# A change to a kernel

A Trainium2 kernel in raw Bass. Each change is traced through the code before it is run; then its result is given, and at the end why.

## The inputs

From the reference program:

~~~python
D_MODEL = 1024
BATCH = 1
SEQ = 512
DEPTH = 2
HEAD_DIM = 64
EPS = 1e-6
N_BRANCH = 3
CONV_WIDTH = D_MODEL
CONV_KERNEL = 31
RET_HEADS = 4
RET_QK_DIM = D_MODEL // RET_HEADS
RET_V_DIM = 2 * RET_QK_DIM
RET_CHUNK = 128
RET_THETA = 10000.0
ATTN_HEADS = D_MODEL // HEAD_DIM
ATTN_KV_HEADS = 4
ATTN_WINDOW = 128
ATTN_BLOCK = 128
ROPE_THETA = 500000.0
ROPE_DIM = HEAD_DIM // 4
IN_SPLITS = (
    2 * CONV_WIDTH,
    CONV_WIDTH,
    RET_HEADS * RET_QK_DIM,
    RET_HEADS * RET_QK_DIM,
    RET_HEADS * RET_V_DIM,
    RET_HEADS * RET_V_DIM,
    ATTN_HEADS * HEAD_DIM,
    ATTN_KV_HEADS * HEAD_DIM,
    ATTN_KV_HEADS * HEAD_DIM,
    ATTN_HEADS * HEAD_DIM,
    N_BRANCH * D_MODEL,
)
IN_WIDTH = sum(IN_SPLITS)
DEPTH_2 = 1
CHUNK = 64
GM_BLOCK = 128
GM_GROUP_DIM = 128
GM_WIDTH = D_MODEL
GM_GROUPS = GM_WIDTH // GM_GROUP_DIM
HG_DK = 128
HG_DV = 128
HG_HEADS = D_MODEL // 128
HG_KWIDTH = HG_HEADS * HG_DK
HG_WIDTH = HG_HEADS * HG_DV
HG_CHUNK = 16
def setup_inputs(seed=0):
    out = dict(first_inputs(seed))
    for name, value in second_inputs(seed + 1).items():
        if name != "x":
            out[name + "_2"] = value
    return out
def setup_inputs(seed=0):
    import zlib
    import numpy as np
    out = dict(_drawn_inputs(seed))
    spreads = {}
    factors = {'conv_b': 3.066,
     'conv_ln_g': 5.144,
     'conv_ln_b': 5.909,
     'q_norm_g': 8.0,
     'k_norm_g': 8.0,
     'attn_sink': 8.0}
    for name, (base, spread) in spreads.items():
        noise = np.random.default_rng([zlib.crc32(name.encode()), seed]).standard_normal(out[name].shape)
        drawn = base * np.exp(spread * noise) if base else spread * noise
        out[name] = __import__('jax').numpy.asarray(drawn.astype(out[name].dtype))
    for name, factor in factors.items():
        out[name] = (out[name] * factor).astype(out[name].dtype)
    return out
~~~

## The kernel

This version passes the check below. Parts that the changes do not touch are left out, as marked.

~~~python
import concourse.bass as bass
from concourse import mybir
from contextlib import ExitStack
P = 128
T = 512
PRIMED = 1
D = 1024
NT = D // P
DEPTH = 2
TAPS = 31
PAD = TAPS // 2
VW = T + 2 * PAD
# ... lines 13 to 18 left out
LN_EPS = 1e-5
LAYER_GROUPS = 39
LAYER_USES = 43
GLU, QKV0, RET, RET3, ATT, ATT_OUT, CONV_GATE, CONV_OUT, RET_GATE, W_OUT = (
    (0, 0), (4, 4), (6, 6), (18, 21), (21, 25), (25, 29), (29, 33), (31, 35), (35, 39), (37, 41))
BLOCK_G = DEPTH * LAYER_GROUPS
BLOCK_U = DEPTH * LAYER_USES
HG, GM_V, HG_OUT, GM_U, GM_OUT, MIX_OUT, PLE = (0, 8, 10, 14, 16, 20, 22)
N_SLABS = 4 * BLOCK_G + 4 * 22 + 2 + 8 + 2 * 22 + 8 * 3
C_NORM, C_CB, C_CG, C_CLB = 0, 8, 16, 24
C_DW = 32
C_BG = C_DW + 8 * TAPS
C_QG, C_KG = C_BG + 24, C_BG + 25
C_SINK = C_BG + 26
C_RD = C_SINK + 16
NVEC = C_RD + 8
B_LN0, B_IN, B_GM, B_LB, B_OG, B_LN1, B_LN2, B_PLE = 0, 16, 80, 96, 112, 120, 136, 152
NVEC2 = 160
U_SIZE = 14208
U_A, U_B, U_C, U_VT, U_SG, U_T, U_VF, U_DT = 0, 2048, 4096, 6144, 8192, 10240, 12288, 13312
def build(nc, ins, out, xsave):
    f32, f32r, i16, i32 = mybir.dt.float32, mybir.dt.float32r, mybir.dt.int16, mybir.dt.int32
    A = mybir.ActivationFunctionType
    O = mybir.AluOpType
    AX = mybir.AxisListType.X
    ctx = ExitStack()
    with ctx:
        def sb(name, shape, dt=f32):
            return ctx.enter_context(nc.sbuf_tensor(name, shape, dt))
        raw = sb("raw", [P, 2, NT * P])
        whi = sb("whi", [P, 4, NT * P], f32r)
        wlo = sb("wlo", [P, 4, NT * P], f32r)
        hhi = sb("hhi", [P, NT, T], f32r)
        hlo = sb("hlo", [P, NT, T], f32r)
        zhi = sb("zhi", [P, NT, T], f32r)
        zlo = sb("zlo", [P, NT, T], f32r)
        cv = sb("cv", [P, NT, VW])
        yr = sb("yr", [P, NT, T])
        tab = sb("tab", [P, 2, T])
        amask = sb("amask", [P, 3 * P])
        ident = sb("ident", [P, P])
        ones = sb("ones", [P, P])
        blk64 = sb("blk64", [P, P])
        rot = sb("rot", [P, P])
# ... lines 63 to 75 stand in the diff
        DT = U[:, U_DT:U_DT + 896]
        RS = U[:, U_DT:U_DT + T]
        KA, KP = tiles(U_A, 2), U[:, U_A + 1024:U_A + 1536]
# ... lines 79 to 86 stand in the diff
        KE, QD, VFH, SMK = (U[:, n * T:(n + 1) * T] for n in (8, 9, 10, 13))
        KT, VTK = tiles(11 * T, 4, P), tiles(12 * T, 4, P)
        VB = tiles(14 * T, 2, 1024)
        SS = tiles(18 * T, 16, P)
        OH, OSQ, HT = (U[:, n * T:(n + 1) * T] for n in (22, 23, 24))
        VG = XC = tiles(0, 8)
        MG2 = PL = tiles(U_C, 8)
        SGB = tiles(U_SG, 4)
        GW = U[:, U_SG + 1024:U_SG + 2048].rearrange("p (a b) -> p a b", a=NT)
        GB = U[:, U_T + 1024:U_T + 2048].rearrange("p (a b) -> p a b", a=NT)
        VNT = tiles(U_VF, 2)
# ... lines 98 to 105 stand in the diff
        raw_in = [sem(f"raw_in{i}") for i in range(2)]
        hi_done, lo_done, slab_done = sem("hi_done"), sem("lo_done"), sem("slab_done")
        evac = [sem(f"evac{b}") for b in range(4)]
        const_in, x_in, x_out, tab_in, vec_in = (sem(n) for n in ("const_in", "x_in", "x_out", "tab_in", "vec_in"))
        gm_in, gb_in, p_in, out_done = (sem(n) for n in ("gm_in", "gb_in", "p_in", "out_done"))
        consts, passed = sem("consts"), sem("passed")
        sq_ready, sq_used, rstd = sem("sq_ready"), sem("sq_used"), sem("rstd")
        ln_mean, ln_cent, pre_ready = sem("ln_mean"), sem("ln_cent"), sem("pre_ready")
        h_ready, z_ready = sem("h_ready"), sem("z_ready")
        layer_done, out_ready = sem("layer_done"), sem("out_ready")
        lg_ready, dt_arg, dt_ready, roped = sem("lg_ready"), sem("dt_arg"), sem("dt_ready"), sem("roped")
        vt_done, vt_ready, score_done, st_ready = (sem(n) for n in ("vt_done", "vt_ready", "score_done", "st_ready"))
        pv_done, o_ready = sem("pv_done"), sem("o_ready")
        osum, omean, ocent, osq, ossq, ovar, orstd = (sem(n) for n in (
            "osum", "omean", "ocent", "osq", "ossq", "ovar", "orstd"))
        a_sq, a_ssq, a_rs, a_kn, a_rot, a_rope = (sem(n) for n in (
            "a_sq", "a_ssq", "a_rs", "a_kn", "a_rot", "a_rope"))
        kv_copied, s_done, m_ready, p_exp, p_ready = (sem(n) for n in (
            "kv_copied", "s_done", "m_ready", "p_exp", "p_ready"))
        t_done, t_ready, ao_done, ao_read = (sem(n) for n in ("t_done", "t_ready", "ao_done", "ao_read"))
        csum, cmean, cssq, cvar, crstd, cn, cs = (sem(n) for n in (
            "csum", "cmean", "cssq", "cvar", "crstd", "cn", "cs"))
        lb_arg, lb_exp, lb_ready, dec_ready = (sem(n) for n in ("lb_arg", "lb_exp", "lb_ready", "dec_ready"))
        f_ready, lf_ready, scan_done, gap_ready, eb_ready, gap_exp, ke_ready, qd_ready = (sem(n) for n in (
            "f_ready", "lf_ready", "scan_done", "gap_ready", "eb_ready", "gap_exp", "ke_ready", "qd_ready"))
        hg_t, hg_tr, hg_sc, hg_sel, vb_ready, hg_p, hg_up, hg_inter = (sem(n) for n in (
            "hg_t", "hg_tr", "hg_sc", "hg_sel", "vb_ready", "hg_p", "hg_up", "hg_inter"))
        hg_osq, hg_var, hg_rstd = sem("hg_osq"), sem("hg_var"), sem("hg_rstd")
        vn_ready, vn_t, vnt_ready, gm_done, gm_read = (sem(n) for n in (
            "vn_ready", "vn_t", "vnt_ready", "gm_done", "gm_read"))
        sg_used = sem("sg_used")
        block = ctx.enter_context(nc.Block())
        def apart(eng):
            eng.sem_inc(passed, 1)
        @block.sync
        def _(sp):
            W = ins["slabs"]
            for s in range(2):
                sp.dma_start(raw[:, s, :], W[s]).then_inc(raw_in[s], 16)
            with sp.Fori(1, N_SLABS // 2) as g:
                for s in range(2):
                    sp.wait_ge(lo_done, g * 2 + (s - 1))
                    sp.dma_start(raw[:, s, :], W[g * 2 + s]).then_inc(raw_in[s], 16)
            for i in range(NT):
# ... lines 150 to 171 left out
        def _(pe):
# ... lines 173 to 176 left out
            def gemm(G, k, outs, first=None):
                pe.wait_ge(lo_done, G * 4 + (k + 1))
                for bank, uses, terms in outs:
                    pe.wait_ge(evac[bank], uses + PRIMED)
                    for n, (r, hi, lo) in enumerate(terms):
# ... lines 182 to 185 left out
                        o = gem[:, bank, :]
                        pe.matmul(o, wh, hi, start=(n == 0), stop=False)
                        pe.matmul(o, wh, lo, start=False, stop=False)
                        mm = pe.matmul(o, wl, hi, start=False, stop=(n == len(terms) - 1))
                mm.then_inc(slab_done, 1)
            def full(G, k, uses, hi, lo, n=NT, first=None, k0=0):
                gemm(G, k, [(k % 4, uses + (k - k0) // 4, [(r, hi[:, r, :], lo[:, r, :]) for r in range(n)])], first)
# ... lines 193 to 199 left out
            def layer(L):
# ... lines 201 to 218 left out
                def turn(hd, v):
                    pe.wait_ge(vt_ready, L * 18 + hd * 4 + max(v - 1, 0) + PRIMED)
                    for tb in range(4):
                        mm = pe.transpose(xp[:, 2 + v % 2, tb * P:(tb + 1) * P],
                                          VF[:, v % 2, tb * P:(tb + 1) * P], ident[:, :])
                    mm.then_inc(vt_done, 1)
                def scores(hd, j):
# ... lines 226 to 231 left out
                    for r in range(2):
                        mm = pe.matmul(xp[:, 2 + j % 2, :], QK[:, 2 + r, j * P:(j + 1) * P], QK[:, r, :],
                                       start=(r == 0), stop=(r == 1))
                    mm.then_inc(score_done, 1)
                def pv(hd, v):
                    if v == 0:
                        pe.wait_ge(st_ready, L * 16 + hd * 4 + 4)
                    for j in range(4):
                        mm = pe.matmul(xp[:, v, :], VT[:, j, v * P:(v + 1) * P], ST[:, j, :],
                                       start=(j == 0), stop=(j == 3))
                    mm.then_inc(pv_done, 1)
# ... lines 243 to 275 left out
                    for k in range(4, 8):
                        hslab(Gn, k, un)
                        if k > 4:
                            pe.wait_ge(evac[(k - 1) % 4], un + 2 + PRIMED)
                            turn(hd + 1, k - 5)
                    pe.wait_ge(evac[3], un + 2 + PRIMED)
                    turn(hd + 1, 3)
                    ret_out(G + 3, u + 3, hd)
                G, u = g0 + RET3[0], u0 + RET3[1]
                gates(G, u, 3)
                hslab(G + 1, 0, u + 1)
                mean(3)
                hslab(G + 1, 1, u + 1)
                hslab(G + 1, 2, u + 1)
                var(3)
                hslab(G + 1, 3, u + 1)
                for v in range(2):
                    pe.wait_ge(evac[2 + v], u + 2 + PRIMED)
                    for tb in range(4):
                        mm = pe.transpose(xp[:, 2 + v, tb * P:(tb + 1) * P],
                                          VF[:, v, tb * P:(tb + 1) * P], ident[:, :])
                    mm.then_inc(vt_done, 1)
                ret_out(G + 2, u + 2, 3)
                def a_norm(n):
                    pe.wait_ge(a_sq, L * 10 + n + 1)
                    pe.matmul(xp[:, 0, :], blk64[:, :], TT[:, 0, :], start=True, stop=True).then_inc(a_ssq, 1)
                def a_turn(n, src):
                    pe.wait_ge(a_kn, L * 10 + n + 1)
                    pe.matmul(xp[:, 1, :], rot[:, :], src, start=True, stop=True).then_inc(a_rot, 1)
                a_norm(0)
                a_turn(0, KA[:, 0, :])
                a_norm(1)
                a_turn(1, KA[:, 1, :])
                with pe.Fori(0, 2) as pr:
                    G, u = g0 + (pr * 2 + ATT[0]), u0 + (pr * 2 + ATT[1])
                    qn, bn = pr * 4 + 2, L * 64 + pr * 32
                    hslab(G, 0, u)
                    hslab(G, 1, u)
                    a_norm(qn)
                    for m in range(3):
                        hslab(G, m + 2, u)
                        a_turn(qn + m, QR[:, m, :])
                        a_norm(qn + (m + 1))
                    hslab(G, 5, u)
# ... lines 320 to 333 stand in the diff
                        n = b % 4
                        pe.wait_ge(p_ready, bn + (b + 1))
                        if b:
# ... lines 337 to 343 stand in the diff
                        pe.wait_ge(t_ready, bn + (b + 1))
                        if n == 0 and b:
                            pe.wait_ge(ao_read, (L * 16 + pr * 8) + b // 4)
                        lo, hi = max(n - 1, 0), min(n + 2, 4)
                        for j in range(lo, hi):
                            c = j - n + 1
                            mm = pe.matmul(xp[hf * 64:hf * 64 + 64, 3, n * P:(n + 1) * P],
                                           VP[:, j, hf * 64:hf * 64 + 64], PT[:, b % 2, c * P:(c + 1) * P],
                                           start=(j == lo), stop=(j == hi - 1))
# ... lines 353 to 361 stand in the diff
                        if b:
                            a_pv(b - 1)
                    a_pv(31)
                def branch_out(G, u, first=None):
                    hslab(G, 0, u)
                    zslab(G, 1, u, first)
                    hslab(G, 2, u)
                    zslab(G, 3, u)
                G, u = g0 + ATT_OUT[0], u0 + ATT_OUT[1]
                branch_out(G, u, (z_ready, L * 40 + 16 + PRIMED))
                pe.wait_ge(csum, L + 1)
                pe.matmul(xp[:, 0, :], ones[:, :], TT[:, 0, :], start=True, stop=True).then_inc(cmean, 1)
                with pe.Fori(1, 4) as it:
                    branch_out(G + it, u + it)
                pe.wait_ge(cssq, L + 1)
                pe.matmul(xp[:, 1, :], ones[:, :], TT[:, 0, :], start=True, stop=True).then_inc(cvar, 1)
                with pe.Fori(0, 2) as it:
                    for k in range(4):
                        hslab(g0 + (it + CONV_GATE[0]), k, u0 + (it + CONV_GATE[1]))
                with pe.Fori(0, 4) as it:
                    branch_out(g0 + (it + CONV_OUT[0]), u0 + (it + CONV_OUT[1]), (z_ready, L * 40 + 24 + PRIMED))
                with pe.Fori(0, 2) as it:
                    for k in range(4):
                        hslab(g0 + (it + RET_GATE[0]), k, u0 + (it + RET_GATE[1]))
                with pe.Fori(0, 2) as it:
                    for k in range(4):
                        zslab(g0 + (it + W_OUT[0]), k, u0 + (it + W_OUT[1]), (z_ready, L * 40 + 32 + PRIMED) if k == 0 else None)
            with pe.Fori(0, DEPTH) as L:
                layer(L)
            def ln_stats(n, src, ready):
                for i in range(NT):
                    ready(i)
                    mm = pe.matmul(xp[:, 0, :], ones[:, :], src(i), start=(i == 0), stop=(i == NT - 1))
                mm.then_inc(ln_mean, 1)
            def ln_squares(n):
                for i in range(NT):
                    pe.wait_ge(sq_ready, 8 * (DEPTH + n) + i + 1)
                    pe.matmul(xp[:, 1, :], ones[:, :], TT[:, i % 2, :], start=(i == 0),
                              stop=(i == NT - 1)).then_inc(sq_used, 1)
            pe.wait_ge(layer_done, DEPTH + PRIMED)
            ln_stats(0, lambda i: XN[:, i, :], lambda i: None)
            ln_squares(0)
            G, u = BLOCK_G + HG, BLOCK_U + HG
            for k in range(4):
                hslab(G, k, u, (h_ready, 8 * DEPTH) if k == 0 else None)
            def head_products(p, slab):
                pe.wait_ge(ke_ready, p * 2 + 2 + PRIMED)
                pe.wait_ge(evac[1], BLOCK_U + 1 + p + PRIMED)
                for n, src in enumerate((KE, VFH)):
                    for tb in range(4):
                        mm = pe.transpose(xp[:, n, tb * P:(tb + 1) * P], src[:, tb * P:(tb + 1) * P], ident[:, :])
                    mm.then_inc(hg_t, 1)
                pe.wait_ge(qd_ready, p + 1 + PRIMED)
                pe.wait_ge(hg_rstd, p + PRIMED)
                for tb in range(4):
                    c = slice(tb * P, (tb + 1) * P)
                    mm = pe.matmul(xp[:, 2, c], KD[:, c], QD[:, c], start=True, stop=True)
                mm.then_inc(hg_sc, 1)
# ... lines 420 to 425 left out
                def states(tb):
# ... lines 427 to 429 left out
                    for n in range(2):
                        mm = pe.matmul(xp[:, n, :], KT[:, tb, :], VB[:, tb % 2, n * T:(n + 1) * T], start=True, stop=True)
                    mm.then_inc(hg_p, 1)
                def inter(tb):
                    pe.wait_ge(hg_up, p * 4 + (tb + 1))
                    for c in range(8):
                        at = tb * P + c * CHUNK16
                        mm = pe.matmul(xp[:, 3, at:at + CHUNK16], SS[:, (tb * 8 + c) % 16, :], QD[:, at:at + CHUNK16],
                                       start=False, stop=(tb == 3 and c == 7), skip_group_check=True)
                    mm.then_inc(hg_inter, 1)
# ... lines 440 to 471 left out
            def spatial(i):
# ... lines 473 to 475 left out
                for tb in range(4):
                    mm = pe.matmul(xp[:, 2 + i % 2, tb * P:(tb + 1) * P], VNT[:, i % 2, tb * P:(tb + 1) * P],
                                   GW[:, i, :], start=True, stop=True)
                mm.then_inc(gm_done, 1)
            for i in range(NT):
                hslab(BLOCK_G + GM_U, i, BLOCK_U + GM_U)
                pe.wait_ge(vn_ready, i + 1)
                for tb in range(4):
                    mm = pe.transpose(xp[:, i % 2, tb * P:(tb + 1) * P], VG[:, i, tb * P:(tb + 1) * P], ident[:, :])
                mm.then_inc(vn_t, 1)
# ... lines 486 to 516 left out
        def _(act):
# ... lines 518 to 521 left out
            for n, (dst, name) in enumerate(((ident, "ident"), (blk64, "blk64"), (rot, "rot"), (amask, "amask"),
# ... lines 523 to 534 left out
            def read(k, dst, func, bias=0.0, scale=1.0, bank=None):
                b = k % 4 if bank is None else bank
                act.activation(dst, gem[:, b, :], func, bias=bias, scale=scale).then_inc(evac[b], 1)
            def inv_sqrt(dst, src, n, eps, count):
                act.activation(dst, src, A.Ln, bias=eps, scale=1.0 / n)
                act.drain()
                act.activation(dst, dst, A.Exp, scale=-0.5).then_inc(count, 1)
            for k in range(3):
                high(0, k, False)
            def layer(L):
# ... lines 545 to 563 left out
                act.activation(NEGLG, vec[:, C_RD:C_RD + 8], A.Exp).then_inc(lg_ready, 1)
# ... lines 565 to 571 left out
                def qk_tick(G, k):
                    tick(G, k)
                    read(k, QK[:, k, :], A.Copy, scale=(1.0 if k < 2 else 1.0 / 16))
# ... lines 575 to 584 left out
                def gates(G, hd):
                    act.wait_ge(dt_arg, L * 4 + hd + 1)
                    act.activation(DT, DT, A.Exp).then_inc(dt_ready, 1)
# ... lines 588 to 614 left out
                    for k in range(4):
                        high(G + 3, k + 3)
                G = g0 + RET3[0]
                gates(G, 3)
                act.wait_ge(roped, L * 8 + 8)
                act.dma_start(tab[:, :, :], ins["tab_att"]).then_inc(tab_in, 16)
                for k in range(2):
                    tick(G + 1, k)
                    read(k, KA[:, k, :], A.Copy)
                squares(3)
                tick(G + 1, 2)
                read(2, VF[:, 0, :], A.Copy)
                act.wait_ge(ovar, L * 4 + 4)
                inv_sqrt(RS, xp[:, 1, :], T, EPS, orstd)
                tick(G + 1, 3)
                read(3, VF[:, 1, :], A.Copy)
                for v in range(2):
                    act.wait_ge(vt_done, L * 18 + 16 + v + 1)
                    act.activation(VTA[:, :, v * P:(v + 1) * P],
                                   xp[:, 2 + v, :].rearrange("p (a b) -> p a b", a=4), A.Copy)\
                        .then_inc(vt_ready, 1)
                for k in range(4):
                    high(G + 2, k + 3)
                def a_inv(n):
                    act.wait_ge(a_ssq, L * 10 + n + 1)
                    inv_sqrt(RS, xp[:, 0, :], 64, EPS, a_rs)
                act.wait_ge(z_ready, L * 40 + 16 + PRIMED)
                for m in range(2):
                    a_inv(m)
                with act.Fori(0, 2) as pr:
                    G, u = g0 + (pr * 2 + ATT[0]), u0 + (pr * 2 + ATT[1])
                    qn = pr * 4 + 2
                    bn = L * 64 + pr * 32
                    for k in range(4):
                        tick(G, k)
                        read(k, QR[:, k, :], A.Copy)
                        if k:
                            a_inv(qn + (k - 1))
                    for m in range(2):
                        tick(G, 4 + m)
                        read(m, SG[:, m, :], A.Silu)
                        if m == 0:
                            a_inv(qn + 3)
                    def exps(b):
# ... lines 659 to 668 stand in the diff
                            .then_inc(p_exp, 1)
                    def turned_p(b):
                        n = b % 4
                        lo, hi = max(1 - n, 0) * P, min(5 - n, 3) * P
# ... lines 673 to 685 stand in the diff
                    with act.Fori(0, 4) as it:
                        G, u = g0 + (it + ph[0]), u0 + (it + ph[1])
                        for k in range(4):
                            tick(G, k)
                            if k % 2 == 0:
                                act.wait_ge(evac[k + 1], u + PRIMED)
                                read(k, SG[:, k // 2, :], A.Sigmoid, bias=vec[:, bass.ds(it * 2 + (base + k // 2), 1)])
                def merged(use):
                    act.wait_ge(evac[1], u0 + use + PRIMED)
                    act.wait_ge(evac[3], u0 + use + PRIMED)
                gate_ticks(ATT_OUT, C_BG + 16)
                act.wait_ge(cvar, L + 1)
                inv_sqrt(RS, xp[:, 1, :], D, EPS, crstd)
                merged(CONV_GATE[1])
                with act.Fori(0, 2) as it:
                    for k in range(4):
                        tick(g0 + (it + CONV_GATE[0]), k)
                        i = it * 4 + k
                        act.wait_ge(z_ready, L * 40 + 24 + it * 4 + PRIMED)
                        read(k, SG[:, k, :], A.Silu)
                        act.wait_ge(cn, L * 8 + i + 1)
                        act.activation(TT[:, 2 + k % 2, :], TT[:, k % 2, :], A.Silu,
                                       bias=vec[:, bass.ds(i + C_CLB, 1)], scale=vec[:, bass.ds(i + C_CG, 1)])\
                            .then_inc(cs, 1)
                act.wait_ge(z_ready, L * 40 + 32 + PRIMED)
                gate_ticks(CONV_OUT, C_BG)
                merged(RET_GATE[1])
                with act.Fori(0, 2) as it:
                    for k in range(4):
                        tick(g0 + (it + RET_GATE[0]), k)
                        act.wait_ge(z_ready, L * 40 + 32 + it * 4 + PRIMED)
                        read(k, SG[:, k, :], A.Sigmoid, bias=vec[:, bass.ds(it * 4 + (C_BG + 8 + k), 1)])
                with act.Fori(0, 2) as it:
                    for k in range(4):
                        high(g0 + (it + W_OUT[0]), k + 3)
                act.wait_ge(layer_done, L + 1 + PRIMED)
                act.dma_start(xsave[L + 1], XN).then_inc(x_out, 16)
            with act.Fori(0, DEPTH) as L:
                layer(L)
            act.dma_start(tab[:, :, :], ins["tab_hg"]).then_inc(tab_in, 16)
            def col(c, i):
                return vec2[:, c + i:c + i + 1] if isinstance(i, int) else vec2[:, bass.ds(i + c, 1)]
            def ln_squares(n, src):
                for i in range(NT):
# ... lines 730 to 736 left out
            act.activation(LBT, LBT, A.Exp).then_inc(lb_exp, 1)
            f_n = B_IN + 24
            def el_f(G, hd):
                tick(G, 0)
                act.wait_ge(ke_ready, hd * 2 + PRIMED)
                act.activation(F1, gem[:, 0, :], A.Sigmoid, bias=col(f_n, hd))
                nbf = NBF[:, hd:hd + 1] if isinstance(hd, int) else NBF[:, bass.ds(hd, 1)]
                read(0, F2, A.Sigmoid, bias=nbf, scale=-1.0)
                act.wait_ge(f_ready, hd + 1)
                act.activation(BC, F1, A.Ln).then_inc(lf_ready, 1)
            def el_i(G, hd):
                tick(G, 1)
                read(1, VFH, A.Identity, bias=col(B_IN + 32, hd))
            def el_exp(hd):
                act.wait_ge(scan_done, hd + 1)
                act.activation(EB, BC, A.Exp)
                act.activation(ENB, BC, A.Exp, scale=-1.0).then_inc(eb_ready, 1)
                act.wait_ge(gap_ready, hd + 1)
                act.activation(E3, F1, A.Exp).then_inc(gap_exp, 1)
            def el_q(G, hd):
                tick(G, 2)
                act.wait_ge(qd_ready, hd + PRIMED)
                read(2, QS, A.Silu, bias=col(B_IN + 16, hd))
            def el_g(G, hd):
                tick(G, 3)
                dst = cv[:, hd, 0:T]
                read(3, dst, A.Silu, bias=col(B_IN + 40, hd))
# ... lines 764 to 794 left out
            for k in range(8):
# ... lines 796 to 800 left out
                read(k, VG[:, k, :], A.Gelu_apprx_tanh, bias=col(B_IN + 8, k))
# ... lines 802 to 804 left out
            def gates2(G, u, base):
                for k in range(4):
                    tick(G, k)
                    if k % 2 == 0:
                        act.wait_ge(evac[k + 1], u + PRIMED)
                        read(k, SGB[:, k // 2, :], A.Sigmoid, bias=base(k // 2))
# ... lines 811 to 819 left out
            for i in range(NT):
                tick(BLOCK_G + GM_U, i)
                read(i, cv[:, i, 0:T], A.Gelu_apprx_tanh, bias=col(B_IN, i))
# ... lines 823 to 841 left out
            for k in range(2, 10):
                tick(Gp, k)
                act.wait_ge(sg_used, max(k - 2 - 3, 0) + PRIMED)
                read(k, SGB[:, k % 4, :], A.Sigmoid, bias=col(B_PLE, k - 2))
# ... lines 846 to 866 left out
        def _(dve):
            tt, ts, stt = dve.tensor_tensor, dve.tensor_scalar, dve.scalar_tensor_tensor
# ... lines 869 to 875 left out
            def split(hi, lo, src, count):
                dve.tensor_copy(hi, src)
                dve.drain()
                tt(lo, src, hi.bitcast(f32), O.subtract).then_inc(count, 1)
            def layer(L):
# ... lines 881 to 890 left out
                with dve.Fori(0, 4) as it:
                    G, u = g0 + (it + GLU[0]), u0 + (it + GLU[1])
                    for k in (1, 3):
                        product(G, k)
                        dve.wait_ge(evac[k - 1], u + 1 + PRIMED)
                        tt(cv[:, it * 2 + k // 2, PAD:PAD + T], gem[:, k, :], SG[:, k // 2, :], O.mult)\
                            .then_inc(evac[k], 1)
                dve.memset(yr[:, :, :], 0.0)
                def conv(i):
# ... lines 900 to 903 left out
                    for n in range(TAPS):
                        a, v = TT[:, n % 2, :], cv[:, i, n:n + T]
                        if n < 2:
                            ts(a, v, DW[:, n:n + 1], None, O.mult)
# ... lines 908 to 914 left out
                def decay_arg(hd):
# ... lines 916 to 918 left out
                    ts(U[:, U_T:U_T + 896], dist[:, :], fwd, -1.0, O.mult, O.mult)
# ... lines 920 to 945 left out
                    tt(TT[:, 2, :], TT[:, 2, :], TT[:, 3, :], O.add).then_inc(count, 1)
                def center(hd):
                    dve.wait_ge(omean, L * 4 + hd + 1)
                    for v in range(4):
                        stt(OT[:, v, :], xp[:, 0, :], -1.0 / T, OT[:, v, :], O.mult, O.add).then_inc(ocent, 1)
                def gated(hd):
                    dve.drain()
                    dve.wait_ge(orstd, L * 4 + hd + 1)
                    for v in range(4):
                        tt(OT[:, v, :], OT[:, v, :], RS, O.mult)
                    dve.drain()
                    for v in range(4):
                        tt(OT[:, v, :], OT[:, v, :], SG[:, v, :], O.mult)
                    dve.drain()
                    for v in range(4):
                        split(zhi[:, v, :], zlo[:, v, :], OT[:, v, :], z_ready)
                def add_out(G, u):
                    for k in range(4):
                        product(G, k)
                        for j in range(2):
                            b, i = (2 * k + j) % 4, 2 * k + j
                            tt(yr[:, i, :], gem[:, b, :], yr[:, i, :], O.add).then_inc(evac[b], 1)
                G, u = g0 + QKV0[0], u0 + QKV0[1]
                dve.drain()
                dve.wait_ge(lg_ready, L + 1)
                dve.wait_ge(tab_in, L * 32 + 16)
                rope(G, u, 0)
                dve.drain()
                rope(G, u, 1)
                dve.drain()
                with dve.Fori(0, 3) as hd:
                    G, u = g0 + (hd * 4 + RET[0]), u0 + (hd * 5 + RET[1])
                    decay_arg(hd)
                    mask_scores(hd)
                    dve.drain()
                    conv(hd * 2)
                    sum4(OT, o_ready, L * 16 + hd * 4 + 4, osum)
                    center(hd)
                    dve.drain()
                    rope(G + 1, u + 1, 0)
                    dve.drain()
                    sum4(ST, osq, L * 16 + hd * 4 + 4, ossq)
                    dve.drain()
# ... lines 989 to 996 stand in the diff
                decay_arg(3)
                mask_scores(3)
                dve.drain()
                conv(6)
                sum4(OT, o_ready, L * 16 + 16, osum)
                center(3)
                dve.drain()
                sum4(ST, osq, L * 16 + 16, ossq)
                gated(3)
                add_out(G + 2, u + 2)
                def square(x, ready=None, n=0):
                    dve.drain()
                    if ready is not None:
                        dve.wait_ge(ready, n)
                    tt(TT[:, 0, :], x, x, O.mult).then_inc(a_sq, 1)
                def a_norm_rope(n, x, gcol, then):
                    dve.wait_ge(a_rs, L * 10 + n + 1)
                    stt(x, x, gcol, RS, O.mult, O.mult).then_inc(a_kn, 1)
                    then()
                    dve.drain()
                    tt(TT[:, 1, :], x, tab[:, 0, :], O.mult)
                    dve.wait_ge(a_rot, L * 10 + n + 1)
                    tt(TT[:, 2, :], xp[:, 1, :], tab[:, 1, :], O.mult)
                    dve.drain()
                    tt(x, TT[:, 1, :], TT[:, 2, :], O.add).then_inc(a_rope, 1)
                square(KA[:, 0, :], evac[0], u + 2 + PRIMED)
                dve.wait_ge(tab_in, L * 32 + 32)
                dve.wait_ge(evac[1], u + 2 + PRIMED)
                a_norm_rope(0, KA[:, 0, :], vec[:, C_KG:C_KG + 1], lambda: square(KA[:, 1, :]))
                a_norm_rope(1, KA[:, 1, :], vec[:, C_KG:C_KG + 1], lambda: None)
                dve.drain()
                dve.wait_ge(vt_ready, L * 18 + 18 + PRIMED)
                apart(dve)
                with dve.Fori(0, 2) as pr:
                    G, u = g0 + (pr * 2 + ATT[0]), u0 + (pr * 2 + ATT[1])
                    qn, bn = pr * 4 + 2, L * 64 + pr * 32
                    dve.tensor_copy(KP, KA[:, pr, :])
                    dve.tensor_copy(SK, vec[:, bass.ds(pr * 8 + C_SINK, 8)])
                    dve.tensor_copy(VP, VTA[:, :, bass.ds(pr * P, P)]).then_inc(kv_copied, 1)
                    dve.drain()
                    ts(NSK, SK, -1.0, None, O.mult)
                    def square_q(k):
                        square(QR[:, k, :], evac[k], u + 1 + PRIMED)
                    square_q(0)
                    for k in range(4):
                        a_norm_rope(qn + k, QR[:, k, :], vec[:, C_QG:C_QG + 1],
# ... lines 1043 to 1060 stand in the diff
                        dve.drain()
                        dve.reciprocal(REC[:, r:r + 1], DEN[:, r:r + 1])
                        dve.drain()
                        ts(PB[:, r, lo:hi], PB[:, r, lo:hi], REC[:, r:r + 1], None, O.mult).then_inc(p_ready, 1)
                    def head_out(q):
                        m, hf = q // 2, q % 2
                        dve.wait_ge(ao_done, L * 16 + pr * 8 + (q + 1))
                        if q % 2 == 0:
                            dve.wait_ge(evac[m], u + 2 + PRIMED)
                        rows = slice(hf * 64, hf * 64 + 64)
                        tt(ZT[rows, m % 2, :], xp[rows, 3, :], SG[rows, m, :], O.mult).then_inc(ao_read, 1)
                        if hf:
# ... lines 1073 to 1082 stand in the diff
                    dve.drain()
                conv(7)
                y = [cv[:, i, PAD:PAD + T] for i in range(NT)]
                def sum8(get, acc):
                    tt(acc, get(0), get(1), O.add)
                    for i in range(2, NT):
                        dve.drain()
                        last = tt(acc, acc, get(i), O.add)
                    return last
                G, u = g0 + ATT_OUT[0], u0 + ATT_OUT[1]
                sum8(lambda i: y[i], TT[:, 0, :]).then_inc(csum, 1)
                def merge_first(it):
                    for k in (1, 3):
                        product(G + it, k)
                        dve.wait_ge(evac[k - 1], u + it + 1 + PRIMED)
                        tt(MG[:, it * 2 + k // 2, :], gem[:, k, :], SG[:, k // 2, :], O.mult)\
                            .then_inc(evac[k], 1)
                merge_first(0)
                dve.wait_ge(cmean, L + 1)
                for i in range(NT):
                    stt(y[i], xp[:, 0, :], -1.0 / D, y[i], O.mult, O.add)
                dve.drain()
                tt(TT[:, 0, :], y[0], y[0], O.mult)
                for i in range(1, NT):
                    tt(TT[:, 1 + i % 2, :], y[i], y[i], O.mult)
                    dve.drain()
                    last = tt(TT[:, 0, :], TT[:, 0, :], TT[:, 1 + i % 2, :], O.add)
                last.then_inc(cssq, 1)
                with dve.Fori(1, 4) as it:
                    merge_first(it)
                dve.wait_ge(crstd, L + 1)
                apart(dve)
                with dve.Fori(0, 2) as it:
                    for k in range(4):
                        i = it * 4 + k
                        tt(TT[:, k % 2, :], cv[:, i, PAD:PAD + T], RS, O.mult).then_inc(cn, 1)
                        product(g0 + (it + CONV_GATE[0]), k)
                        dve.wait_ge(evac[k], u0 + (it + CONV_GATE[1] + 1) + PRIMED)
                        dve.wait_ge(cs, L * 8 + i + 1)
                        tt(TT[:, 2 + k % 2, :], TT[:, 2 + k % 2, :], SG[:, k, :], O.mult)
                        dve.drain()
                        split(zhi[:, i, :], zlo[:, i, :], TT[:, 2 + k % 2, :], z_ready)
                        dve.drain()
                with dve.Fori(0, 4) as it:
                    for k in (1, 3):
# ... lines 1128 to 1130 left out
                        tt(TT[:, k // 2, :], gem[:, k, :], SG[:, k // 2, :], O.mult).then_inc(evac[k], 1)
# ... lines 1132 to 1146 left out
                with dve.Fori(0, 2) as it:
                    for k in range(4):
                        i = it * 4 + k
                        product(g0 + (it + W_OUT[0]), k)
                        tt(XN[:, i, :], gem[:, k, :], XN[:, i, :], O.add).then_inc(evac[k], 1)
# ... lines 1152 to 1162 left out
            def ln_scale(n, src, dst, gcol, each):
                dve.wait_ge(rstd, DEPTH + n + 1)
                for i in range(NT):
                    tt(src(i), src(i), RS, O.mult)
                    dve.drain()
                    each(i, ts(dst(i), src(i), col(gcol, i), col(gcol + NT, i), O.mult, O.add))
# ... lines 1169 to 1173 left out
            ts(NBF, vec2[:, B_IN + 24:B_IN + 32], -1.0, None, O.mult)
# ... lines 1175 to 1183 left out
            dve.reciprocal(OML, OML)
# ... lines 1185 to 1187 left out
            ts(OML, LB, -1.0, 1.0, O.mult, O.add).then_inc(lb_ready, 1)
# ... lines 1189 to 1194 left out
            def el_f(hd):
                dve.wait_ge(evac[0], BU + 1 + hd + PRIMED)
                ts(F1, F1, lcol(OML, hd), lcol(LB, hd), O.mult, O.add).then_inc(f_ready, 1)
# ... lines 1198 to 1221 left out
            def head_start(p):
                dve.drain()
                dve.tensor_copy(DECS, chunks(EB)[:, :, CHUNK16 - 1]).then_inc(dec_ready, 1)
# ... lines 1225 to 1234 left out
            def update(tb, p):
# ... lines 1236 to 1238 left out
                for c in range(8):
                    m = tb * 8 + c
                    last = stt(SS[:, (m + 1) % 16, :], SS[:, m % 16, :], DECS[:, m:m + 1],
# ... lines 1242 to 1280 left out
            def merge(G, u, tile, first):
                for k in (1, 3):
# ... lines 1283 to 1285 left out
                    if first:
                        tt(m, gem[:, k, :], SGB[:, k // 2, :], O.mult).then_inc(evac[k], 1)
                    else:
                        tt(TT[:, k // 2, :], gem[:, k, :], SGB[:, k // 2, :], O.mult).then_inc(evac[k], 1)
# ... lines 1290 to 1319 left out
            with dve.Fori(0, 2) as it:
                for k in range(4):
                    i = it * 4 + k
                    product(BLOCK_G + (it + MIX_OUT), k)
                    stt(XC[:, i, :], yr[:, i, :], ALPHA, gem[:, k, :], O.mult, O.add).then_inc(evac[k], 1)
# ... lines 1325 to 1338 left out
            for n in FF_GROUPS:
                with dve.Fori(0, n // 2) as it:
                    G, u = Gp + (it + (2 + m0 // 4)), up + (it + (4 + m0 // 4))
                    for k in (3, 5):
# ... lines 1343 to 1345 left out
                        tt(TT[:, j, :], gem[:, k % 4, :], SGB[:, j, :], O.mult).then_inc(evac[k % 4], 1)
# ... lines 1347 to 1350 left out
                with dve.Fori(0, 2) as it:
                    for k in range(2, 6):
                        product(Gp + (it + (2 + m0 // 4)), k)
                        y = cv[:, it * 4 + (k - 2), 0:T]
                        tt(y, gem[:, k % 4, :], y, O.add).then_inc(evac[k % 4], 1)
# ... lines 1356 to 1363 left out
def kernel(**inputs):
# ... lines 1365 to 1370 left out
    def put(tiles):
        slabs.append(tiles.reshape(tiles.shape[0], P, NT * P))
# ... lines 1373 to 1475 left out
    amask = np.zeros((P, 3 * P), f)
    amask[:, 0:P] = np.where(col >= part, f(0), bad)
    amask[:, 2 * P:] = np.where(col <= part, f(0), bad)
# ... lines 1479 to 1482 left out
    arrays = {
# ... lines 1484 to 1488 left out
        "ident": np.eye(P, dtype=f), "blk64": (part // 64 == col // 64).astype(f), "rot": rot, "amask": amask,
# ... lines 1490 to 1501 left out
~~~

## The check

Each version is built for the chip and then run in the instruction-level simulator with its race detector on. The run must end, and the outputs must be finite and agree with the reference within bounds. A version can fail by a data race, a semaphore race, a deadlock, NaN or inf, wrong values, a read of memory that it has not written, or a refusal by the build. The simulator fills memory that was never written with NaN and refuses most reads of bytes that still belong to an earlier tile.

## Change 1, to the kernel above

~~~diff
--- before.py
+++ after.py
@@ -63,13 +63,15 @@
         vec = sb("vec", [P, NVEC])
         vec2 = sb("vec2", [P, NVEC2])
         dist = sb("dist", [P, 896], i16)
-        sm = sb("sm", [P, 104])
+        sm = sb("sm", [P, 112])
         lbs = sb("lbs", [P, 40])
         U = sb("U", [P, U_SIZE])
         gem = ctx.enter_context(nc.psum_tensor("gem", [P, 4, T], f32))
         xp = ctx.enter_context(nc.psum_tensor("xp", [P, 4, T], f32))
         def tiles(off, n, w=T):
             return U[:, off:off + n * w].rearrange("p (a b) -> p a b", a=n)
+        def sbank(b):
+            return (xp if b % 4 < 2 else gem)[:, b % 2, :]
         QK, OT, ST, SG, TT, VF = (tiles(U_A, 4), tiles(U_B, 4), tiles(U_C, 4), tiles(U_SG, 4),
                                   tiles(U_T, 4), tiles(U_VF, 2))
         VT = tiles(U_VT, 4)
@@ -79,8 +81,8 @@
         VTA = tiles(U_VT, 4, 256)
         VP = tiles(U_VT + 1024, 4, P)
         QR = tiles(U_B, 4)
-        PB = tiles(U_C, 2, 384)
-        PT = tiles(U_C + 768, 2, 384)
+        PB = tiles(U_C, 3, 384)
+        PT = tiles(U_C + 1152, 2, 384)
         ZT = tiles(U_VF, 2)
         MG, XN = tiles(U_A, 8), tiles(U_C, 8)
         F1, F2, BC, EB, ENB, E3, QS, KD = (U[:, n * T:(n + 1) * T] for n in range(8))
@@ -98,8 +100,8 @@
         GW2 = tiles(U_SG + 1024, 2)
         NEGLG, SK, NSK, DW = sm[:, 0:8], sm[:, 8:16], sm[:, 16:24], sm[:, 24:56]
         EPS, EPS5, ONE = sm[:, 56:57], sm[:, 57:58], sm[:, 58:59]
-        MX, NM, RSUM, ES, DEN, REC = (sm[:, c:c + 2] for c in (60, 62, 64, 66, 68, 70))
-        DECS = sm[:, 72:104]
+        MX, NM, RSUM, ES, DEN, REC = (sm[:, c:c + 3] for c in (59, 62, 65, 68, 71, 74))
+        DECS = sm[:, 80:112]
         LB, OML, NBF, LBT = lbs[:, 0:8], lbs[:, 8:16], lbs[:, 16:24], lbs[:, 24:40]
         def sem(name):
             return ctx.enter_context(nc.semaphore(name))
@@ -320,14 +322,16 @@
                     a_turn(qn + 3, QR[:, 3, :])
                     def qk(b):
                         m, hf, n = b // 8, b // 4 % 2, b % 4
+                        if b in (2, 3):
+                            pe.wait_ge(evac[b % 2], u + 2 + PRIMED)
                         if b == 0:
                             pe.wait_ge(kv_copied, L * 2 + pr + 1)
                             pe.wait_ge(a_rope, L * 10 + qn + 4)
-                        if b >= 2:
-                            pe.wait_ge(p_exp, bn + (b - 1))
+                        if b >= 4:
+                            pe.wait_ge(p_exp, bn + (b - 3))
                         lo, hi = max(n - 1, 0), min(n + 2, 4)
                         c = (lo - n + 1) * P
-                        pe.matmul(xp[:, b % 2, c:c + (hi - lo) * P], QR[hf * 64:hf * 64 + 64, m, n * P:(n + 1) * P],
+                        pe.matmul(sbank(b)[:, c:c + (hi - lo) * P], QR[hf * 64:hf * 64 + 64, m, n * P:(n + 1) * P],
                                   KP[hf * 64:hf * 64 + 64, lo * P:hi * P], start=True, stop=True)\
                             .then_inc(s_done, 1)
                     def turn_p(b):
@@ -337,7 +341,7 @@
                             pe.wait_ge(t_ready, bn + b)
                         for j in range(max(n - 1, 0), min(n + 2, 4)):
                             c = j - n + 1
-                            mm = pe.transpose(xp[:, 2, c * P:(c + 1) * P], PB[:, b % 2, c * P:(c + 1) * P], ident[:, :])
+                            mm = pe.transpose(xp[:, 2, c * P:(c + 1) * P], PB[:, b % 3, c * P:(c + 1) * P], ident[:, :])
                         mm.then_inc(t_done, 1)
                     def a_pv(b):
                         hf, n = b // 4 % 2, b % 4
@@ -353,9 +357,10 @@
                         if n == 3:
                             mm.then_inc(ao_done, 1)
                     qk(0)
+                    qk(1)
                     for b in range(32):
-                        if b + 1 < 32:
-                            qk(b + 1)
+                        if b + 2 < 32:
+                            qk(b + 2)
                         if b % 16 == 0:
                             hslab(G, 6 + b // 16, u)
                         turn_p(b)
@@ -659,10 +664,10 @@
                         n = b % 4
                         lo, hi = max(1 - n, 0) * P, min(5 - n, 3) * P
                         act.wait_ge(m_ready, bn + (b + 1))
-                        if b >= 2:
-                            act.wait_ge(t_done, bn + (b - 1))
-                        r = b % 2
-                        act.activation(PB[:, r, lo:hi], xp[:, r, lo:hi], A.Exp, bias=NM[:, r:r + 1], scale=0.125,
+                        if b >= 3:
+                            act.wait_ge(t_done, bn + (b - 2))
+                        r = b % 3
+                        act.activation(PB[:, r, lo:hi], sbank(b)[:, lo:hi], A.Exp, bias=NM[:, r:r + 1], scale=0.125,
                                        accum_out=RSUM[:, r:r + 1])
                         act.activation(ES[:, r:r + 1], NM[:, r:r + 1], A.Exp,
                                        bias=SK[:, (b // 8 + b // 4 % 2 * 4):(b // 8 + b // 4 % 2 * 4) + 1])\
@@ -673,13 +678,14 @@
                         act.wait_ge(t_done, bn + (b + 1))
                         act.activation(PT[:, b % 2, lo:hi], xp[:, 2, lo:hi], A.Copy).then_inc(t_ready, 1)
                     exps(0)
+                    exps(1)
                     for b in range(32):
-                        if b + 1 < 32:
-                            exps(b + 1)
                         if b % 16 == 0:
                             tick(G, 6 + b // 16)
                             read(2 + b // 16, SG[:, 2 + b // 16, :], A.Silu)
                         turned_p(b)
+                        if b + 2 < 32:
+                            exps(b + 2)
                 act.wait_ge(z_ready, L * 40 + 24 + PRIMED)
                 act.dma_start(XN, xsave[L]).then_inc(x_in, 16)
                 def gate_ticks(ph, base):
@@ -989,8 +995,8 @@
                     dve.wait_ge(ovar, L * 4 + hd + 1)
                     rope(G + 1, u + 1, 1)
                     dve.drain()
+                    gated(hd)
                     conv(hd * 2 + 1)
-                    gated(hd)
                     add_out(G + 3, u + 3)
                     dve.drain()
                 G, u = g0 + RET3[0], u0 + RET3[1]
@@ -1043,18 +1049,18 @@
                                     (lambda: square_q(k + 1)) if k < 3 else (lambda: None))
                     dve.drain()
                     def maxes(b):
-                        n, r = b % 4, b % 2
+                        n, r = b % 4, b % 3
                         lo, hi = max(1 - n, 0) * P, min(5 - n, 3) * P
                         c = b // 8 + b // 4 % 2 * 4
                         dve.wait_ge(s_done, bn + (b + 1))
                         apart(dve)
-                        dve.tensor_tensor_reduce(xp[:, r, lo:hi], xp[:, r, lo:hi], amask[:, lo:hi], 1.0, -3e38,
+                        dve.tensor_tensor_reduce(sbank(b)[:, lo:hi], sbank(b)[:, lo:hi], amask[:, lo:hi], 1.0, -3e38,
                                                  O.add, O.max, MX[:, r:r + 1])
                         dve.drain()
                         ts(NM[:, r:r + 1], MX[:, r:r + 1], -0.125, NSK[:, c:c + 1], O.mult, O.min)\
                             .then_inc(m_ready, 1)
                     def normalise(b):
-                        n, r = b % 4, b % 2
+                        n, r = b % 4, b % 3
                         lo, hi = max(1 - n, 0) * P, min(5 - n, 3) * P
                         dve.wait_ge(p_exp, bn + (b + 1))
                         tt(DEN[:, r:r + 1], RSUM[:, r:r + 1], ES[:, r:r + 1], O.add)
@@ -1073,10 +1079,11 @@
                             dve.drain()
                             split(zhi[:, pr * 4 + m, :], zlo[:, pr * 4 + m, :], ZT[:, m % 2, :], z_ready)
                     maxes(0)
+                    maxes(1)
                     for b in range(32):
                         normalise(b)
-                        if b + 1 < 32:
-                            maxes(b + 1)
+                        if b + 2 < 32:
+                            maxes(b + 2)
                         if b % 4 == 1 and b > 1:
                             head_out(b // 4 - 1)
                     head_out(7)
~~~

### Trace

1. Hunks in order.
   - `sm` grows 104 to 112 columns, and `sbank(b)` is new: xp banks 0, 1 for b%4 = 0, 1 and gem banks 0, 1 for b%4 = 2, 3.
   - `PB` has three slots and `PT` moves to U_C+1152.
   - MX, NM, RSUM, ES, DEN and REC get three columns each, and DECS moves to 80:112.
   - PE `qk`: new `evac` wait for b = 2, 3, `p_exp` lag of four, output in `sbank(b)`.
   - `turn_p` reads `PB[:, b % 3]`, and PE runs qk two ahead.
   - ACT `exps`: slot b%3, `t_done` lag of three, two primed, `exps(b + 2)` after `turned_p(b)`.
   - DVE: `gated(hd)` goes before `conv(hd * 2 + 1)`.
   - `maxes` and `normalise` use r = b%3, with maxes two ahead.

2. Space and overlap. PB covers U_C+0..1152 and PT covers U_C+1152..1920, below U_VT = U_C+2048. In `sm`, EPS, EPS5 and ONE hold 56..58; the triples start at 59, 62, 65, 68, 71, 74 and end at 77; DECS holds 32 columns from 80. No two meet.
   Bytes per partition: raw 8192, whi and wlo 32768, hhi/hlo/zhi/zlo 65536, cv 17344, yr 16384, tab 4096, amask 1536, four squares 2048, vec 330 columns 1320, vec2 640, dist 1792, sm 448, lbs 160, U 56832. The sum is 209096, against about 208 KiB. It fits by about 3,700 bytes.

3. PT now reaches into U_C+1536..1920, which is ST[3]. Could an ST reader still be alive? PE's pv for head 3 and DVE's `sum4(ST, osq, L * 16 + 16, ossq)` both precede `gated(3)`, and ACT waits `z_ready, L * 40 + 16 + PRIMED` before the attention loops. Afterwards XN is loaded over U_C behind `z_ready, L * 40 + 24 + PRIMED`; the last of those splits follows `ao_done`, so PE has read PT. Closed.

4. gem banks 0 and 1 at entry. In group G, slabs 0..5 use banks 0, 1, 2, 3, 0, 1, and slabs 6, 7 (b = 0 and 16) use banks 2, 3. So the last user of gem 0 is slab 4, read by `read(k, SG[:, m, :], A.Silu)`, and of gem 1 is slab 5. Slab 4's gemm waited for u+1+PRIMED, so its read brings evac[0] to u+2+PRIMED. `pe.wait_ge(evac[b % 2], u + 2 + PRIMED)` picks evac[0] for b=2 and evac[1] for b=3, with the exact count. ACT performs both reads before `exps(0)`, so the wait cannot be circular.

5. gem banks 0 and 1 at exit. On its bank the next group's slab 0 waits only for evac[0] ≥ u+2+PRIMED, which is already met, while b=30 has used gem 0 and b=31 gem 1. Can that gemm land on a score still being read? PE runs `a_pv(31)` first, which waits `t_ready` bn+32. That increment is ACT's turned_p(31), which waited `t_done` 32; PE's turn_p(31) waited `p_ready` 32, and DVE's normalise(31) waited `p_exp` 32. Both exps and maxes on those banks are therefore finished. This holds for pr=0 into pr=1 and for pr=1 into `branch_out`.

6. Reuse within the loop. qk(4) writes xp 0, last used by b=0, and waits p_exp bn+1. qk(17) writes xp 1 after b=13, and waits bn+14. qk(31) writes gem 1 after b=27, and waits bn+28. Each count is exps(b-4). p_exp sits on the ES activation behind the PB activation on strict-FIFO ACT, and exps(b) waits m_ready, so DVE's masked write is finished too. For b = 0, 1 the entry wait `a_rope` qn+4 covers the last rope read of xp 1; xp 0's last a_inv precedes that through a_rs.

7. PSUM conflicts. The Trainium skill's PSUM page makes two engines in one bank and quadrant an error. During scores, gem 2 and 3 take the slab gemms, xp 2 the transposes and xp 3 the outputs. One score bank passes PE, then DVE (s_done), then ACT (m_ready), then PE (p_exp). Four scores sit in four different banks. Each qk is a single `start=True` matmul, so cleared bits there strand no open group. Its columns match maxes: n=0 gives 128..384, n=3 gives 0..256.

8. Three-slot buffers. exps(3) overwrites PB[0], which turn_p(0) read: the wait is t_done bn+1. exps(16): t_done bn+14, that is turn_p(13). exps(31): bn+29, turn_p(28). RSUM and ES slot b%3 was last read by normalise(b-3). m_ready for b comes from maxes(b), after normalise(b-2) in DVE order and past a drain, so that read is over. NM slot of maxes(b+2) belonged to b-1; normalise(b) just waited p_exp bn+b+1, which covers exps(b-1). In pr=1, b<3 omits the t_done wait, but ACT already waited for count 32 in turned_p(31).

9. PT still has two slots. turned_p(b) writes PT[b%2] after t_done b+1, and a_pv(b-2) precedes turn_p(b) on PE. The TensorE page says matmuls complete in program order, so that read is over.

10. Deadlock, first trips. PE: qk(0), qk(1), qk(2) on evac[0], slab 6, turn_p(0). DVE: maxes(0), maxes(1), then normalise(0) on p_exp 1, then maxes(2) on s_done 3, already issued. ACT: exps(0), exps(1), tick 6, turned_p(0), exps(2) on m_ready 3. Before the change exps(1) also preceded tick 6.
   At b=5, DVE runs normalise(5), maxes(7), head_out(0). PE issues qk(7) (needs p_exp 4) and turn_p(5) before a_pv(4), which waits for ao_read from head_out(0); ao_done came from a_pv(3) at trip 4. At b=16, qk(18) needs p_exp 15, and slab 7 then follows; ACT has finished exps(17) and comes to tick 7. At b=30 and 31 nothing is issued ahead. No cycle.

11. gated before conv. Does gated(hd) overwrite zhi and zlo while PE reads head hd-1? The previous trip ended with `add_out(G + 3, u + 3)`, whose `product` calls wait for each slab, so no. Its own wait, `orstd`, stands unchanged behind a drain. gated writes OT, zhi, zlo; the printed conv lines use TT, cv and DW. Parts of conv and of ACT's head loop are left out; nothing printed makes ACT need conv before orstd, and releasing z_ready earlier only frees OT, SG and z buffers that conv does not print as used.

12. Weighing. The riskiest access is the score in gem banks 0 and 1: entry is closed by the new evac wait with the right count, exit by `t_ready` bn+32 ahead of the next gemm. The remaining doubt is the unprinted part of conv and of ACT's head loop. The forecast is that the version should pass.

Verdict before the run: it passes the check (chance of passing: 88 in 100).

### Result

The version passed the check.

## Why change 1 passed

A near version was refused by the build:

~~~text
IndexError: index -2 for dimension 1 is out of range [0, 4) for [128, 4, 512]. Note bass does not support negative indexing.
  line 395, in _: layer(L)
  line 359, in layer: qk(0)
  line 334, in qk: pe.matmul(sbank(b)[:, c:c + (hi - lo) * P], QR[hf * 64:hf * 64 + 64, m, n * P:(n + 1) * P],
  line 74, in sbank: return (xp[:, b % 4, :], gem[:, b % 4 - 2, :])[b % 4 // 2]
~~~

From that version to this one:

~~~diff
--- before.py
+++ after.py
@@ -72,5 +72,5 @@
             return U[:, off:off + n * w].rearrange("p (a b) -> p a b", a=n)
         def sbank(b):
-            return (xp[:, b % 4, :], gem[:, b % 4 - 2, :])[b % 4 // 2]
+            return (xp if b % 4 < 2 else gem)[:, b % 2, :]
         QK, OT, ST, SG, TT, VF = (tiles(U_A, 4), tiles(U_B, 4), tiles(U_C, 4), tiles(U_SG, 4),
                                   tiles(U_T, 4), tiles(U_VF, 2))
@@ -101,5 +101,5 @@
         NEGLG, SK, NSK, DW = sm[:, 0:8], sm[:, 8:16], sm[:, 16:24], sm[:, 24:56]
         EPS, EPS5, ONE = sm[:, 56:57], sm[:, 57:58], sm[:, 58:59]
-        MX, NM, RSUM, ES, DEN = (sm[:, c:c + 3] for c in (59, 62, 65, 68, 71))
+        MX, NM, RSUM, ES, DEN, REC = (sm[:, c:c + 3] for c in (59, 62, 65, 68, 71, 74))
         DECS = sm[:, 80:112]
         LB, OML, NBF, LBT = lbs[:, 0:8], lbs[:, 8:16], lbs[:, 16:24], lbs[:, 24:40]
@@ -1066,5 +1066,7 @@
                         tt(DEN[:, r:r + 1], RSUM[:, r:r + 1], ES[:, r:r + 1], O.add)
                         dve.drain()
-                        ts(PB[:, r, lo:hi], PB[:, r, lo:hi], DEN[:, r:r + 1], None, O.divide).then_inc(p_ready, 1)
+                        dve.reciprocal(REC[:, r:r + 1], DEN[:, r:r + 1])
+                        dve.drain()
+                        ts(PB[:, r, lo:hi], PB[:, r, lo:hi], REC[:, r:r + 1], None, O.mult).then_inc(p_ready, 1)
                     def head_out(q):
                         m, hf = q // 2, q % 2
~~~

Two rules from the code carry the pass. A score bank may be refilled only after the score that used it four blocks earlier has been exponentiated. The borrowed `gem` banks 0 and 1 must be free at entry and at exit.

`pe.wait_ge(p_exp, bn + (b - 3))` gives the first: `qk(4)` waits for bn+1, which is `exps(0)`. `pe.wait_ge(evac[b % 2], u + 2 + PRIMED)` guards entry, since ACT's reads of slabs 4 and 5 bring those counts there. At exit, `a_pv(31)` waits for `t_ready` bn+32, behind `turned_p(31)`, before PE issues another gemm. The Trainium skill makes two engines in one bank and quadrant an error.

The near version never reached this. Its `sbank` built the tuple `(xp[:, b % 4, :], gem[:, b % 4 - 2, :])` and then selected one entry. Python evaluates both, so `qk(0)` asked for `gem` index 0 - 2 = -2, exactly the index in the message, which adds that negative indexing is unsupported. `(xp if b % 4 < 2 else gem)[:, b % 2, :]` picks the tensor first and indexes once with 0 or 1, naming the same four banks. The build stopped before its other differences, `O.divide` in place of `dve.reciprocal` and the missing `REC`, could be tested.

On a chip. No chip run of this version is shown, and a pass in the simulator leaves that open.

The trace in hindsight. The forecast was right. Steps 4 to 6 decided it: entry count u+2+PRIMED, exit count bn+32 and the four-block `p_exp` lag all recount, as do the byte total 209096 and the waits in steps 8 to 10. No step's conclusion is false, but step 4 misquotes ACT's read of slab 4: the code has `read(m, SG[:, m, :], A.Silu)`, and m = 0 is what names `gem` bank 0 and evac[0]. Step 1 gave the bank map of `sbank` correctly, but no step tested whether its index stays non-negative, which is where the near version stopped; `b % 2` is 0 or 1. Step 4 rests partly on the bodies of `hslab` and `tick`, and step 11 on those of `product` and `conv` and on ACT's head loop, all left out at least in part. The result settles step 11's doubt about moving `gated(hd)` for the simulator run.

To carry over. When a helper spreads a rotating buffer over two PSUM tensors, check the index at the first trips for each tensor, including one in a branch or tuple entry that is evaluated but not selected. Then check that the borrowed banks are waited for at entry and drained before their old user returns.
